# A change to a kernel

A Trainium2 kernel in raw Bass. Each change is traced through the code before it is run; then its result is given, and at the end why.

## The inputs

From the reference program:

~~~python
D_MODEL = 1024
BATCH = 1
SEQ = 512
DEPTH = 1
GDN_HEADS = 8
GDN_DK = 128
GDN_DV = 128
SSD_HEADS = 16
SSD_HEADDIM = 64
SSD_GROUPS = 2
SSD_STATE = 128
CONV_K = 4
CHUNK = 64
D_FF = 2816
FFN_CONV_K = 3
EPS = 1e-6
GDN_QK = GDN_HEADS * GDN_DK
GDN_V = GDN_HEADS * GDN_DV
SSD_D = SSD_HEADS * SSD_HEADDIM
SSD_BC = SSD_GROUPS * SSD_STATE
SSD_HPG = SSD_HEADS // SSD_GROUPS
MIX_WIDTH = GDN_V + SSD_D
GDN_CONV_CH = 2 * GDN_QK + GDN_V
SSD_CONV_CH = SSD_D + 2 * SSD_BC
IN_SPLITS = (GDN_QK, GDN_QK, GDN_V, GDN_V, GDN_HEADS, GDN_HEADS,
             SSD_D, SSD_D, SSD_BC, SSD_BC, SSD_HEADS)
D_IN_PROJ = sum(IN_SPLITS)
DEPTH_2 = 2
Q_BLOCK = 128
NORM_EPS = 1e-6
SB_HEADS = 8
SB_HEAD_DIM = 64
SB_WIDTH = SB_HEADS * SB_HEAD_DIM
POOL_WINDOWS = (2, 4, 8, 16)
POOL_GROUPS = len(POOL_WINDOWS)
POOL_WIDTH = D_MODEL - SB_WIDTH
POOL_GROUP_DIM = POOL_WIDTH // POOL_GROUPS
EVEN_IN_WIDTH = 3 * SB_WIDTH + POOL_WIDTH
EVEN_MIX_WIDTH = SB_WIDTH + POOL_WIDTH
GLA_HEADS = 4
def setup_inputs(seed=0):
    out = dict(first_inputs(seed))
    for name, value in second_inputs(seed + 1).items():
        if name != "x":
            out[name + "_2"] = value
    return out
def setup_inputs(seed=0):
    import zlib
    import numpy as np
    out = dict(_drawn_inputs(seed))
    spreads = {}
    factors = {'ffn_conv_b': 2.775,
     'mix_norm_even_2': 5.283,
     'sb_q_gain_2': 8.0,
     'sb_k_gain_2': 8.0,
     'mix_norm_odd_2': 4.386,
     'gla_b_a_2': 26.933,
     'gla_o_gain_2': 23.639,
     'ffn_norm_2': 4.37,
     'ffn_conv_b_2': 8.0}
    for name, (base, spread) in spreads.items():
        noise = np.random.default_rng([zlib.crc32(name.encode()), seed]).standard_normal(out[name].shape)
        drawn = base * np.exp(spread * noise) if base else spread * noise
        out[name] = __import__('jax').numpy.asarray(drawn.astype(out[name].dtype))
    for name, factor in factors.items():
        out[name] = (out[name] * factor).astype(out[name].dtype)
    return out
~~~

## The kernel

This version passes the check below. Parts that the changes do not touch are left out, as marked.

~~~python
from contextlib import ExitStack
import numpy as np
import concourse.bass as bass
from concourse import mybir
F32 = mybir.dt.float32
F32R = mybir.dt.float32r
ALU = mybir.AluOpType
ACT = mybir.ActivationFunctionType
P = 128
S = 512
D = 1024
KD = D // P
F = 2816
KF = F // P
HALF = KF // 2
TILE = 4 * S
# ... lines 17 to 22 stand in the diff
class Columns:
    def __init__(self):
        self.start, self.n = {}, 0
    def add(self, name, n):
        self.start[name] = self.n
        self.n += n
def columns():
    c = Columns()
    for name, n in (("eps", 1), ("g_pre_mix", 8), ("g_post_mix", 8), ("g_pre_ffn", 8), ("g_post_ffn", 8),
                    ("g_even", 8), ("g_odd", 8), ("g_ffn_2", 16), ("ffn", 3 * 44 * 4), ("conv", 24 * 5),
                    ("gdn_norm", 1), ("ssd_conv", 12 * 5), ("ssd_d", 8), ("ssd_norm", 8), ("sb_gain", 2),
                    ("pool_scale", 4), ("gla_b", 4), ("gla_gain", 2),
                    ("rows", 48), ("pool_count", 64)):
        c.add(name, n)
    return c
def program(nc, x_in, w8, w11, par_in, cst_in, small_in, out, plan):
    cols = columns()
    ctx = ExitStack()
    with ctx:
        top = [(nc.sbuf_base + 31) // 32 * 32]
        def fixed(name, shape, dt=F32):
            t = nc.alloc_sbuf_tensor_at(name, shape, dt, offset=top[0])
            top[0] += (4 * shape[1] + 31) // 32 * 32
            return t
        X = fixed("X", [P, KD * S])
        base_h = top[0]
        HH = fixed("HH", [P, KD * S], F32R)
        HL = fixed("HL", [P, KD * S], F32R)
# ... lines 51 to 58 stand in the diff
        assert (base_h - base_w) % LINE == 0
        FREE = top[0] + (base_h - top[0]) % LINE
        TMP = nc.sbuf_usable_end - 6 * TILE
        TMP -= (TMP - base_h) % LINE
        def place(name, n, offset, dt=F32):
            assert offset >= FREE and offset + 4 * n <= nc.sbuf_usable_end, name
            return nc.alloc_sbuf_tensor_at(name, [P, n], dt, offset=offset)
        ident, ones, upper, lower, halves = (cst[:, k * P:(k + 1) * P] for k in range(5))
        neg_lower, neg_ones, hidden = (cst[:, k * P:(k + 1) * P] for k in range(12, 15))
        level = [cst[:, (5 + k) * P:(6 + k) * P] for k in range(7)]
        def col(name, k=0, n=1):
            c = cols.start[name] + k
            return par[:, c:c + n]
        def dcol(name, k):
            return par[:, bass.ds(k + cols.start[name], 1)]
        def tile(t, k):
            return t[:, k * S:(k + 1) * S]
        def dtile(t, k):
            return t[:, bass.ds(k * S, S)]
        sq = [place(f"sq{j}", S, TMP + j * TILE) for j in range(2)]
        hn = [place(f"hn{j}", S, TMP + (2 + j) * TILE) for j in range(2)]
        ln = place("ln", S, TMP + 4 * TILE)
        rs = place("rs", S, TMP + 5 * TILE)
        squares = place("squares", KD * S, FREE + 24 * TILE)
        taps = [place(f"taps{j}", S, TMP + j * TILE) for j in range(4)]
# ... lines 84 to 93 stand in the diff
        sems = {}
        def sem(name):
            if name not in sems:
                sems[name] = ctx.enter_context(nc.semaphore(name))
            return sems[name]
        params_in, small_loaded, x_loaded = sem("params_in"), sem("small_loaded"), [sem(f"x_loaded{j}") for j in range(KD // 2)]
        raw_in = [sem(f"raw_in{j}") for j in range(RAW)]
        w_hi_ready, w_lo_ready = sem("w_hi_ready"), sem("w_lo_ready")
        unit_done = sem("unit_done")
        acc_read = sem("acc_read")
        sq_ready, sq_summed, rms_ready = sem("sq_ready"), sem("sq_summed"), sem("rms_ready")
        sq_added = sem("sq_added")
        hn_ready, hh_ready, h_ready = sem("hn_ready"), sem("hh_ready"), sem("h_ready")
        tap_ready, conv_step = sem("tap_ready"), sem("conv_step")
        silu_ready, prod_ready, fh_ready, f_ready = (sem(n) for n in ("silu_ready", "prod_ready", "fh_ready", "f_ready"))
        scaled = sem("scaled")
        x_ready = sem("x_ready")
        ln_ready = sem("ln_ready")
        out_stored = sem("out_stored")
        NORM_COLUMNS, ALL_PARAMS = 9, 16 * 9
        assert cols.start["eps"] == 0 and cols.start["g_pre_mix"] == 1
        def log_exp(act):
            nc.scalar.preload_act_table_set("natural_log_exp_and_others")
        def load_units(sp, src, n0, u0, count):
            kt = src.shape[2] // P
            def group(n0, u0, size, i):
                for j in range(size):
                    u, unit = u0 + j, n0 + j if i is None else i * RAW + (n0 + j)
                    if u >= RAW:
                        sp.wait_ge(w_lo_ready, at(u - RAW + 1, i, RAW))
                    sp.dma_start(raw[u % RAW][:, 0:kt * P],
                                 src[bass.ds(unit, 1), :, :].rearrange("a p c -> p (a c)")
                                 ).then_inc(raw_in[u % RAW], 16)
            head = count % RAW + (RAW if u0 == 0 else 0)
            group(n0, u0, head, None)
            with sp.Fori(0, (count - head) // RAW) as i:
                group(n0 + head, u0 + head, RAW, i)
        def split_hi(act, u, i, per, kt, first=None, behind=SPLIT):
            hi = whi[u % SPLIT] if first is None else first[0]
            act.wait_ge(raw_in[u % RAW], at(16 * (u // RAW + 1), i, 16 * per // RAW))
            if u >= behind and first is None:
                act.wait_ge(unit_done, at(u - behind + 1, i, per))
            nc.scalar.activation(hi[:, 0:kt * P], raw[u % RAW][:, 0:kt * P], ACT.Copy).then_inc(w_hi_ready, 1)
        def split_lo(dve, u, i, per, kt, first=None, behind=SPLIT):
            hi, lo = (whi[u % SPLIT], wlo[u % SPLIT]) if first is None else first
            dve.wait_ge(w_hi_ready, at(u + 1, i, per))
            nc.vector.tensor_tensor(lo[:, 0:kt * P], raw[u % RAW][:, 0:kt * P],
                                    hi[:, 0:kt * P].bitcast(F32), ALU.subtract).then_inc(w_lo_ready, 1)
        def last_splits(split, eng, u, j, kt, nxt):
            if nxt is None:
                split(eng, u, None, 0, kt)
            elif j == 2:
                for m in range(2):
                    split(eng, u + m, None, 0, kt, nxt[m])
            else:
                split(eng, u + 1, None, 0, kt, None, 2 * SPLIT)
        def next_splits(split, eng, c):
            split(eng, c["u"] + 3, None, 0, KD, None, 2 * SPLIT)
            if c["fan"] == 3:
                split(eng, c["u"] + 4, None, 0, KD)
        def accum(c, j):
            spare = c["spare"]
            return spare[j] if j < len(spare) else acc[(c["t"] + j) % 2]
        def busy(out, w, n):
            for _ in range(n):
                nc.tensor.matmul(out[:, :], w[:, 0:P], w[:, 0:S], start=True, stop=True)
        def fan(pe, c, hi, lo, ready, after=None):
            u0, n = c["u"], c["fan"]
            w = [c["first"][j] if j < 2 else (whi[(u0 + j) % SPLIT], wlo[(u0 + j) % SPLIT]) for j in range(n)]
            pe.wait_ge(w_lo_ready, u0 + n)
            for k in range(KD):
                pe.wait_ge(ready[0], ready[1] + k + 1)
                for j in range(n):
                    a, (wh, wl) = c["spare"][j], (x[:, k * P:(k + 1) * P] for x in w[j])
                    nc.tensor.matmul(a[:, :], wh, tile(hi, k), start=k == 0, stop=False)
                    nc.tensor.matmul(a[:, :], wh, tile(lo, k), start=False, stop=False)
                    last = nc.tensor.matmul(a[:, :], wl, tile(hi, k), start=False, stop=k == KD - 1)
                    if k == KD - 1:
                        last.then_inc(unit_done, 1)
                if after and k in after:
                    after[k]()
        def multiply(pe, u, t, i, per, per_t, kt, hi, lo, start=True, stop=True, ready=None, part=None, c=None):
            w, a, m = u % SPLIT, acc[t % 2], None
            if c and u - c["u"] < len(c["spare"]) + 2:
                m = u - c["u"]
                a = accum(c, m)
            if not part:
                pe.wait_ge(w_lo_ready, at(u + 1, i, per))
                if m is not None:
                    pe.wait_ge(acc_read, c["t"])
                elif start and t >= 2:
                    pe.wait_ge(acc_read, at(t - 1, i, per_t))
            for k in range(kt) if part is None else range(kt * part // 4, kt * (part + 1) // 4):
                if ready:
                    pe.wait_ge(ready[0], ready[1] + k + 1)
                wh, wl = whi[w][:, k * P:(k + 1) * P], wlo[w][:, k * P:(k + 1) * P]
                nc.tensor.matmul(a[:, :], wh, tile(hi, k), start=start and k == 0, stop=False)
                nc.tensor.matmul(a[:, :], wh, tile(lo, k), start=False, stop=False)
                last = nc.tensor.matmul(a[:, :], wl, tile(hi, k), start=False, stop=stop and k == kt - 1)
            if part in (None, 3):
                last.then_inc(unit_done, 1)
        def rms_act(act, summed, r, width):
            act.wait_ge(sq_summed, summed)
            nc.scalar.activation(ln[:, :], ss[:, :], ACT.Ln, scale=1.0 / width, bias=col("eps")).then_inc(ln_ready, 1)
            act.wait_ge(ln_ready, r + 1)
            nc.scalar.activation(rs[:, :], ln[:, :], ACT.Exp, scale=-0.5).then_inc(rms_ready, 1)
        def norm_pe(pe, c):
            pe.wait_ge(params_in, 32)
# ... lines 202 to 209 stand in the diff
        def norm_act(act, c, made):
            for k in range(KD):
                act.wait_ge(*made(k))
                square(act, c, tile(X, k), k, sq, hn[0])
            split_hi(act, 0, None, 0, KD, early[0])
            act.wait_ge(params_in, 32)
            rms_act(act, c["ssum"] + 1, c["rms"], D)
            split_hi(act, 1, None, 0, KD, early[1])
            for k in range(KD):
                act.wait_ge(hn_ready, c["hn"] + k + 1)
                nc.scalar.activation(tile(HH, k), tile(normed_x, k), ACT.Copy).then_inc(hh_ready, 1)
            split_hi(act, 2, None, 0, KD, None, 2 * SPLIT)
        def norm_dve(dve, c, gain):
            for k in range(1, KD):
                dve.wait_ge(sq_ready, c["sq"] + k + 1)
                if k > 1:
                    dve.wait_ge(sq_added, c["add"] + k - 1)
                nc.vector.tensor_tensor(hn[0][:, :], hn[0][:, :], sq[k % 2][:, :], ALU.add).then_inc(sq_added, 1)
            split_lo(dve, 0, None, 0, KD, early[0])
            dve.wait_ge(params_in, 32)
            dve.wait_ge(rms_ready, c["rms"] + 1)
            for k in range(KD + 1):
                if k < KD:
                    nc.vector.scalar_tensor_tensor(out=tile(normed_x, k), in0=tile(X, k), scalar=col(gain[0], gain[1] + k),
                                                   in1=rs[:, :], op0=ALU.mult, op1=ALU.mult).then_inc(hn_ready, 1)
                if k:
                    dve.wait_ge(hh_ready, c["hh"] + k)
                    nc.vector.tensor_tensor(tile(HL, k - 1), tile(normed_x, k - 1), tile(HH, k - 1).bitcast(F32),
                                            ALU.subtract).then_inc(h_ready, 1)
                if k == 1:
                    split_lo(dve, 1, None, 0, KD, early[1])
            split_lo(dve, 2, None, 0, KD)
        POOLED = 4
        def later_act(act, c, gain, made):
            for k in range(KD):
                act.wait_ge(*made(k))
                nc.scalar.activation(tile(HH, k), tile(X, k), ACT.Copy, scale=col(gain[0], gain[1] + k)).then_inc(hh_ready, 1)
                nc.scalar.activation(tile(squares, k), tile(X, k), ACT.Square).then_inc(sq_ready, 1)
            next_splits(split_hi, act, c["next"])
            rms_act(act, c["ssum"] + KD - POOLED + 1, c["rms"], D)
        def ahead_act(act, c, gain, made, k):
            act.wait_ge(*made(k))
            nc.scalar.activation(tile(HH, k), tile(X, k), ACT.Copy, scale=col(gain[0], gain[1] + k)).then_inc(hh_ready, 1)
# ... lines 253 to 269 left out
        def tail_act(act, c, gain, made):
            ahead_act(act, c, gain, made, KD - 1)
            last_splits(split_hi, act, c["next"]["u"] + 1, 3, KD, c["next"]["first"])
            next_splits(split_hi, act, c["next"])
            rms_act(act, c["ssum"] + 2, c["rms"], D)
        def later_low(dve, c, gain, k):
            dve.wait_ge(hh_ready, c["hh"] + k + 1)
            nc.vector.scalar_tensor_tensor(out=tile(HL, k), in0=tile(X, k), scalar=col(gain[0], gain[1] + k),
                                           in1=tile(HH, k).bitcast(F32), op0=ALU.mult,
# ... lines 279 to 323 left out
        def up_act(act, c):
            u0, t0, p0 = c["u"], c["t"], c["pair"]
            def body(g, i):
                def n(base, per):
                    return at(base + per * g, i, per)
                for j in range(4):
                    u, p = u0 + 4 * g + j, p0 + 2 * g + j // 2
                    act.wait_ge(unit_done, n(u0 + j + 1, 4))
                    if g or j == 3:
                        split_hi(act, u + 2, i, 4, HALF if g == KF // 2 - 1 and j >= 2 else KD)
# ... lines 334 to 350 left out
        def up_dve(dve, c):
            u0, t0 = c["u"], c["t"]
            def body(g, i):
                def n(base, per):
                    return at(base + per * g, i, per)
                for j in range(4):
                    scale(dve, c, 4 * g + j, i, 4)
                    if g or j == 3 or (j == 2 and c["fan"] == 2):
                        split_lo(dve, u0 + 4 * g + j + 2, i, 4, HALF if g == KF // 2 - 1 and j >= 2 else KD)
                    a = accum(c, 4 * g + j)
                    k = n((c["ffn"] * 2 * KF + j) * 4, 16)
                    w = (lambda m: col("ffn", k + m)) if i is None else (lambda m: dcol("ffn", k + m))
                    dve.wait_ge(tap_ready, n(c["tap"] + j + 1, 4))
                    nc.vector.scalar_tensor_tensor(out=taps[j][:, 1:S], in0=a[:, 0:S - 1], scalar=w(1),
                                                   in1=taps[j][:, 1:S], op0=ALU.mult,
                                                   op1=ALU.add).then_inc(conv_step, 1)
                    dve.wait_ge(conv_step, n(c["conv"] + j + 1, 4))
                    nc.vector.scalar_tensor_tensor(out=taps[j][:, 2:S], in0=a[:, 0:S - 2], scalar=w(0),
                                                   in1=taps[j][:, 2:S], op0=ALU.mult,
                                                   op1=ALU.add).then_inc(acc_read, 1)
            groups(dve, KF // 2, body, 2)
        def up_pool(pool, c):
            t0, p0 = c["t"], c["pair"]
            def body(g, i):
                def n(base, per):
                    return at(base + per * g, i, per)
                for b in range(2):
                    pool.wait_ge(silu_ready, n(p0 + b + 1, 2))
                    pool.wait_ge(acc_read, n(t0 + 2 * b + 2, 4))
                    nc.gpsimd.tensor_tensor(taps[2 * b][:, :], taps[2 * b][:, :], taps[2 * b + 1][:, :],
                                            ALU.mult).then_inc(prod_ready, 1)
                    pool.wait_ge(fh_ready, n(p0 + b + 1, 2))
                    pair = n(b, 2)
                    o, h = (tile(FL, pair), tile(FH, pair)) if i is None else (dtile(FL, pair), dtile(FH, pair))
                    nc.gpsimd.tensor_tensor(o, taps[2 * b][:, :], h.bitcast(F32), ALU.subtract).then_inc(f_ready, 1)
            groups(pool, KF // 2, body, 2)
        def up_pe(pe, c):
            u0, t0 = c["u"], c["t"]
            def body(g, i):
                if g == 0:
                    first_units(pe, c)
                for j in range(4):
                    m = 4 * g + j
                    if m >= c["fan"]:
                        multiply(pe, u0 + m, t0 + m, i, 4, 4, KD, HH, HL, c=None if i is not None else c)
            groups(pe, KF // 2, body, 2)
        def first_units(pe, c):
            if c["norm"]["ahead"]:
                fan(pe, c, HH, HL, (h_ready, c["h"] - KD), {KD - 2: lambda: squares_pe(pe, c["norm"], hn[0])})
# ... lines 400 to 406 stand in the diff
            u0, t0 = c["u"], c["t"]
            per = 4 // units
            def body(g, i):
                for j in range(4):
                    h = j % units
                    multiply(pe, u0 + 4 * g + j, t0 + per * g + j // units, i, 4, per, kt,
                             hi[h] if isinstance(hi, tuple) else hi[:, h * kt * S:(h + 1) * kt * S],
                             lo[h] if isinstance(lo, tuple) else lo[:, h * kt * S:(h + 1) * kt * S],
                             start=h == 0, stop=h == units - 1,
                             ready=(ready[0], ready[1] + h * kt) if g == 0 and j < max(units, begun) else None,
                             part=3 if g == 0 and j < begun else None)
                    if first and g == 0 and j == 0:
                        first()
                    if square and g == 2 * units - 1 and j == 2:
                        squares_pe(pe, c, hn[0])
            groups(pe, 2 * units, body)
            if square:
                last_square_pe(pe, c, sq)
        def back_act(act, c, kt, units, kt_next, y=None, ahead=None):
            log_exp(act)
            def body(g, i):
                for j in range(4):
                    act.wait_ge(unit_done, at(c["u"] + 4 * g + j + 1, i, 4))
                    k = 4 * g // units + j // units
                    if y and j % 2:
                        square(act, c, acc[(c["t"] + k) % 2][:, :], k, sq, hn[0])
                    u, last = c["u"] + 4 * g + j + 2, g == 2 * units - 1 and j >= 2
                    if last and ahead and j == 3:
                        continue
                    if last and kt_next:
                        last_splits(split_hi, act, u, j, kt_next, c["next_first"])
                    elif not last:
                        split_hi(act, u, i, 4, kt)
                    if ahead and (j + 1) % units == 0:
                        ahead_act(act, *ahead, k)
            groups(act, 2 * units, body, 2 * units - 1 if y or ahead else 1)
        def back_dve(dve, c, kt, units, kt_next, dst=None, ahead=None):
            per = 4 // units
            def body(g, i):
# ... lines 446 to 465 left out
        GH, GC, CH = 4, 8, 64
        off = [FREE]
        def scratch(name, tiles):
            t = place(name, tiles * S, off[0])
            off[0] += tiles * TILE
# ... lines 471 to 475 left out
        gla_decay = place("gla_decay", GH * GC, FREE + 43 * TILE)
        gla_abs, gla_min, gla_cum, gla_exp0, gla_exp1 = (place(n, S, TMP + k * TILE) for k, n in
                                                         enumerate(("gla_abs", "gla_min", "gla_cum", "gla_exp0", "gla_exp1")))
        gla_exp = [gla_exp0, gla_exp1]
        gla_sq = [place(f"gla_sq{j}", S, FREE + j * TILE) for j in range(8)]
        gla_rs = [place(f"gla_rs{j}", S, at) for j, at in enumerate((FREE + 16 * TILE, FREE + 17 * TILE, TMP, TMP + TILE))]
        PH, PL = place("PH", KD * S, FREE + 8 * TILE, F32R), place("PL", KD * S, FREE + 34 * TILE, F32R)
# ... lines 483 to 561 left out
        def gla_dve(dve, c):
            u0, t0 = c["u"], c["t"]
            def lo(j):
# ... lines 565 to 571 left out
            lo(0)
            dve.wait_ge(g_reset, 2)
            for h in range(GH):
                lo(K0 + h)
# ... lines 576 to 593 left out
            for j in range(2 * GH):
                lo(V0 + j)
# ... lines 596 to 598 left out
            for h in range(GH):
                lo(Q0 + h)
# ... lines 601 to 627 left out
            for j in range(KD - 2):
                lo(R0 + j)
# ... lines 630 to 634 left out
            for k in range(KD):
                if k == 4:
                    low(k - 1)
                    lo(R0 + KD - 2)
# ... lines 639 to 666 left out
        def gla_pe(pe, c):
            u0, t0 = c["u"], c["t"]
            def mult(j):
                multiply(pe, u0 + j, t0 + j, None, 0, 0, KD, HH, HL, c=c)
# ... lines 671 to 709 left out
            def keys_values(i):
# ... lines 711 to 714 left out
                for h in range(GH):
                    for m in range(2):
                        lo = CH * m
                        last = nc.tensor.matmul(bank[2 * m + h // 2][:, (h % 2) * 256:(h % 2 + 1) * 256],
                                                gla_ktok[lo:lo + CH, h * S + i * P:h * S + (i + 1) * P],
                                                gla_vtok[lo:lo + CH, i * D + h * 256:i * D + (h + 1) * 256],
# ... lines 721 to 726 left out
            for j in range(2 * GH):
                if j == 2 * GH - 2:
                    head_sums(0)
                    head_sums(1)
                    for part in range(4):
                        multiply(pe, u0 + R0 + j, t0 + R0 + j, None, 0, 0, KD, HH, HL, c=c, part=part)
# ... lines 733 to 742 left out
        off[0] = FREE
        NP, HD = 4, 64
        MH = place("MH", KD * S, off[0], F32R)
        ML = place("ML", KD * S, off[0] + KD * TILE, F32R)
        off[0] += 2 * KD * TILE
# ... lines 748 to 756 left out
        sb_qgain = place("sb_qgain", 1, TMP - 32)
        sb_rs, sb_ln = scratch("sb_rs", 1), scratch("sb_ln", 1)
        b_const, b_hi, b_bound, b_lo = (sem("sb_" + n) for n in ("constants_ready", "high_ready", "bounded_ready", "low_ready"))
        off[0] += TILE
        sb_cr = place("sb_cr", S, off[0] - TILE, F32R)
        ident_r, neg_lower_r, neg_ones_r, hidden_r = (sb_cr[:, k * P:(k + 1) * P] for k in range(4))
        off[0] += TILE
        assert off[0] <= TMP
        sb_f, sb_r = (place(n, 28 * S, FREE + 16 * TILE, dt) for n, dt in (("sb_f", F32), ("sb_r", F32R)))
# ... lines 766 to 865 left out
        def sb_dve(dve, c):
            u0, t0 = c["u"], c["t"]
            def lo(j):
# ... lines 869 to 897 left out
            for j in range(3):
                lo(j)
            turned(0)
            lo(3)
            turned(1)
            turned(2)
            for j in range(4):
                lo(4 + j)
# ... lines 906 to 911 left out
            lo(8)
# ... lines 913 to 915 left out
            lo(9)
# ... lines 917 to 988 left out
        def sb_pe(pe, c):
            u0, t0 = c["u"], c["t"]
            def mult(j):
                multiply(pe, u0 + j, t0 + j, None, 0, 0, KD, HH, HL, c=c)
# ... lines 993 to 1042 left out
                for kb in range(4):
                    for j in range(2):
                        h, r = 2 * i + j, slice(HD * j, HD * j + HD)
                        last = nc.tensor.matmul(bank[4][r, span(kb)], sb_vtok[:, kb * S + h * HD:kb * S + (h + 1) * HD],
                                                of_block(sb_f, W_AT, (j, kb)), start=kb == 0, stop=kb == 3, skip_group_check=True)
                last.then_inc(b_o, 1)
            def turn_v(j):
                pe.wait_ge(acc_read, t0 + j + 1)
                if j >= 2:
                    pe.wait_ge(b_vcopied, j - 1)
                turn(pe, bank[j % 2], tile(sb_vf, j % 2)).then_inc(b_vturned, 1)
            first_units(pe, c)
            mult(3)
            turn_v(0)
            for j in range(4):
                mult(4 + j)
                if j == 0:
                    turn_v(1)
                    turn_v(2)
                if j == 1:
                    turn_v(3)
                if j >= 2:
                    project_pool(j - 2)
            mult(8)
            project_pool(2)
            mult(9)
            sum_qk(0)
            project_pool(3)
            mult(10)
            sum_qk(1)
            pe.wait_ge(b_vcopied, 4)
            pe.wait_ge(b_const, 2)
            def later_unit(u):
                if u < 16:
                    if u >= 12:
                        pe.wait_ge(b_ln, u - 9)
                    mult(u)
            nxt = c["project"]
            def begin(m, part):
                if part == 0:
# ... lines 1083 to 1089 stand in the diff
                later_unit(11 + 2 * i)
                if last:
                    begin(0, 2)
                if i:
                    values(i - 1)
                sums(i, SUMMED[0:3])
                if last:
                    begin(1, 0)
                    begin(1, 1)
                sums(i, SUMMED[3:7])
                if not last:
                    sum_qk(2 + 2 * i)
                sums(i, SUMMED[7:8])
                if not last:
                    sum_qk(3 + 2 * i)
                later_unit(12 + 2 * i)
                if i == NP - 2:
                    begin(0, 0)
                    begin(0, 1)
            values(NP - 1)
            begin(1, 2)
        NC, NH = S // P, 8
        off[0] = FREE
        def scratch1(name, n, dt=F32):
            t = place(name, n * S, off[0], dt)
            off[0] += n * TILE
            assert off[0] <= FREE + 32 * TILE
            return t
        O = place("O", 8 * S, FREE + 32 * TILE)
        DL = place("DL", 8 * S, FREE + 32 * TILE, F32R)
        DH = place("DH", 8 * S, FREE + 40 * TILE, F32R)
        Y1 = place("Y1", 8 * S, FREE + 24 * TILE)
        sq1 = [place(f"sq1_{j}", S, FREE + (20 + j) * TILE) for j in range(2)]
        tab0 = FREE + 48 * TILE
        t_soft, t_ld, t_exp = (place(n, k, tab0 + 4 * o) for n, k, o in (
            ("t_soft", 128, 0), ("t_ld", 96, 128), ("t_exp", 288, 224)))
        t_nbe, t_beta, t_neg, t_sum, t_negsum = (raw[0][:, KD * P + o:KD * P + o + k] for k, o in (
            (32, 0), (32, 32), (24, 64), (32, 88), (32, 120)))
        conv_out = scratch1("conv_out", 4)
        l_tab, l_arg, l_soft = (place("l_" + n, S, FREE + k * TILE) for k, n in enumerate(("tab", "arg", "soft")))
# ... lines 1130 to 1192 left out
        def begin_pe(pe, c):
            for k in range(KD):
# ... lines 1195 to 1202 left out
                for m in range(2):
                    a, (wh, wl) = bank[3 + m], (x[:, k * P:(k + 1) * P] for x in early[m])
                    if k == 0:
                        pe.wait_ge(w_lo_ready, m + 1)
                    nc.tensor.matmul(a[:, :], wh, tile(HH, k), start=k == 0, stop=False)
                    nc.tensor.matmul(a[:, :], wh, tile(HL, k), start=False, stop=False)
                    last = nc.tensor.matmul(a[:, :], wl, tile(HH, k), start=False, stop=k == KD - 1)
                    if k == KD - 1:
                        last.then_inc(unit_done, 1)
        def chunk_sums_pe(pe):
            pe.wait_ge(a_dve, 4)
            for k, m in enumerate((upper, ones, lower)):
                nc.tensor.matmul(bank[1][:, 96 * k:96 * k + 96], m, t_ld[:, :], start=True, stop=True).then_inc(a_pe, 1)
        def at_tile(name, k, n=1):
            return place(name, n * S, FREE + k * TILE)
# ... lines 1218 to 1235 left out
        AM, QK, QD, KN = (at_tile("l_" + n, 8 + 8 * k, 8) for k, n in enumerate(("am", "qk", "qd", "kn")))
        conv_q, conv_k = [at_tile(f"l_q{j}", 40 + j) for j in range(2)], [at_tile(f"l_k{j}", 42 + j) for j in range(2)]
        l_sq, l_rs = [at_tile(f"l_sq{j}", 44 + j) for j in range(2)], [at_tile(f"l_rs{j}", 46 + j) for j in range(2)]
        l_qn, l_gb, l_e, l_eu, l_eg = (at_tile("l_" + n, 3 + k) for k, n in enumerate(("qn", "gb", "e", "eu", "eg")))
        l_blk, l_tmp, l_inv = at_tile("l_blk", 0, 2), at_tile("l_tmp", 2), small
        conv_v, l_z = at_tile("l_v", 40), [at_tile(f"l_z{j}", 42 + 2 * j) for j in range(2)]
        l_xt = [at_tile(f"l_xt{j}", k) for j, k in enumerate((45, 41, 43))]
        l_x, l_m, l_yt, l_small, l_t, l_vb, l_kd = (at_tile("l_" + n, k) for n, k in (
            ("x", 46), ("m", 47), ("yt", 5), ("small", 6), ("t", 7), ("vb", 3), ("kd", 4)))
        l_ors = place("l_ors", S, tab0 + 512 * 4)
# ... lines 1246 to 1254 left out
        BATCHES = ((0, 1, 2), (3, 4, 5), (6, 7))
        BATCH_AT = (0, 64, 0)
# ... lines 1257 to 1285 left out
        def prep_act(act, c):
# ... lines 1287 to 1297 left out
            split_hi(act, u0 + 4, None, 0, KD, None, 2 * SPLIT)
            tables_act(act)
            beta_act(act)
            for h in range(1, NH + 1):
# ... lines 1302 to 1310 left out
                for k, (conv, n) in enumerate(((conv_q, 1), (conv_k, 2))):
                    act.wait_ge(acc_read, t0 + 2 * p + n + 1)
                    nc.scalar.activation(conv[p % 2][:, :], conv[p % 2][:, :], ACT.Silu).then_inc(s_step, 1)
                for k, conv in enumerate((conv_q, conv_k)):
# ... lines 1315 to 1428 left out
        def prep_pe(pe, c):
            def unit(n, part=None):
                multiply(pe, c["u"] + n, n % 2 if n in (3, 4) else c["t"] + n, None, 0, 0, KD, HH, HL, part=part)
# ... lines 1432 to 1668 left out
        def heads_pe(pe, c):
            def unit(n, part):
                multiply(pe, c["u"] + n, c["t"] + n, None, 0, 0, KD, HH, HL, part=part)
# ... lines 1672 to 1783 left out
            multiply(pe, c["u"] + 36, c["t"] + 36, None, 0, 0, KD, HH, HL)
        def load_l1(sp, c):
            place_of = [4 * h + j for h in range(NH) for j in (1, 2)] + [3, 4, 7] + [
                4 * h + j for k in range(NH - 2) for h, j in ((k + 1, 4), (k + 2, 3))] + [4 * (NH - 1) + 4] + list(range(33, 53))
            def block_rows(h):
                batch = next(b for b in range(3) if h in BATCHES[b])
                first = BATCH_AT[batch] + 16 * BATCHES[batch].index(h)
                return slice(first, first + 16)
# ... lines 1792 to 1817 left out
            for n, k in enumerate(place_of, 1):
# ... lines 1819 to 1916 left out
        def rest_pe(pe, c, k, part=None):
            u, t, _ = unit_counts(c, k)
            multiply(pe, u, t, None, 0, 0, KD, HH, HL, part=part)
        def ssd_act(act, c):
# ... lines 1921 to 1926 left out
            def chunks(g, first):
                log_exp(act)
                decays(4 * g)
                for k in range(NC):
                    if k < NC - 1:
                        decays(4 * g + k + 1)
                    rest_act(act, c, first + k)
# ... lines 1934 to 1937 left out
                for k in range(NC):
                    rest_silu(act, c, first + k, d_zs)
# ... lines 1940 to 1966 left out
            def high(g):
                for k in range(4):
                    act.wait_ge(d_o, 4 * g + k + 1)
                    nc.scalar.activation(tile(HH, 4 * g + k), sd_x[g][k], ACT.Copy).then_inc(hh_ready, 1)
# ... lines 1971 to 1978 left out
        def ssd_dve(dve, c):
# ... lines 1980 to 1994 left out
            def chunks(g, first):
                masked(g, 0)
                steps(g, 0)
                for k in range(NC):
# ... lines 1999 to 2023 left out
                    rest_dve(dve, c, first + k)
# ... lines 2025 to 2060 left out
            def low(g):
                for k in range(4 * g, 4 * g + 4):
                    dve.wait_ge(hh_ready, c["hh"] + 8 + k + 1)
                    nc.vector.tensor_tensor(tile(HL, k), sd_x[g][k % 4], tile(HH, k).bitcast(F32), ALU.subtract).then_inc(h_ready, 1)
# ... lines 2065 to 2101 left out
        def ssd_pe(pe, c):
# ... lines 2103 to 2121 left out
            def chunks(g, first):
                for k in range(NC):
# ... lines 2124 to 2126 left out
                    else:
                        rest_pe(pe, c, first, 0)
                        rest_pe(pe, c, first, 1)
                        if g:
                            rest_pe(pe, c, first, 2)
# ... lines 2132 to 2137 left out
                    if k:
                        rest_pe(pe, c, first + k, 0)
                        rest_pe(pe, c, first + k, 1)
                    if k or g == 0:
                        rest_pe(pe, c, first + k, 2)
                    if k == 0:
                        rest_pe(pe, c, first, 3)
# ... lines 2145 to 2161 left out
                    if k:
                        rest_pe(pe, c, first + k, 3)
# ... lines 2164 to 2181 left out
        total1 = place("total1", S, FREE + 22 * TILE)
        def mix_acc(c, k):
            return bank[k - 1] if k in (2, 3) else acc[(c["t"] + k) % 2]
        def mix_act(act, c):
            log_exp(act)
            for m, (k, h) in enumerate(MIX):
# ... lines 2188 to 2197 left out
        def mix_dve(dve, c):
            for m, (k, h) in enumerate(MIX):
# ... lines 2200 to 2210 left out
        def mix_pe(pe, c):
            for m, (k, h) in enumerate(MIX):
                u, w, a = c["u"] + m, (c["u"] + m) % SPLIT, mix_acc(c, k)
# ... lines 2214 to 2216 left out
                hi, lo = ((DH, DL), (HH, HL))[h]
                for j in range(KD):
                    if m in (0, 4):
                        pe.wait_ge(h_ready, c["h"] - 2 * KD + h * KD + j + 1)
                    wh, wl = whi[w][:, j * P:(j + 1) * P], wlo[w][:, j * P:(j + 1) * P]
                    nc.tensor.matmul(a[:, :], wh, tile(hi, j), start=h == 0 and j == 0, stop=False)
                    nc.tensor.matmul(a[:, :], wh, tile(lo, j), start=False, stop=False)
                    last = nc.tensor.matmul(a[:, :], wl, tile(hi, j), start=False, stop=h == 1 and j == KD - 1)
                last.then_inc(unit_done, 1)
                if m == 1:
                    ssd_sums(pe, 1)
                if m == len(MIX) - 2:
                    squares_pe(pe, c, total1)
            last_square_pe(pe, c, sq1)
        def load_mix(sp, c):
            for m, (k, h) in enumerate(MIX):
                u = c["u"] + m
                sp.wait_ge(w_lo_ready, u - RAW + 1)
                sp.dma_start(raw[u % RAW][:, 0:KD * P], w8[c["w8"] + 2 * k + h:c["w8"] + 2 * k + h + 1, :, :].rearrange(
                    "a p c -> p (a c)")).then_inc(raw_in[u % RAW], 16)
        def l1_act(act, c):
            act.wait_ge(params_in, ALL_PARAMS)
            tables_in_act(act, c)
            prep_act(act, c)
            heads_act(act, c)
            ssd_act(act, c)
        def l1_dve(dve, c):
            dve.wait_ge(params_in, ALL_PARAMS)
            prep_dve(dve, c)
            heads_dve(dve, c)
            ssd_dve(dve, c)
        def l1_pool(pool, c):
            prep_pool(pool, c)
            heads_pool(pool, c)
            ssd_pool(pool, c)
        def l1_pe(pe, c):
            prep_pe(pe, c)
            heads_pe(pe, c)
            ssd_pe(pe, c)
        SPARE = {"up": (1, 2, 3, 4, 5), "sb": (2, 3, 4, 5), "gla": (4, 5, 2, 3)}
        FIRST = {("project1", None): 1, ("down", True): 0, ("project", "MH"): 2, ("down", False): 0, ("project", "HH"): 0}
        n = dict(next_first=None, u=-1, t=0, sq=0, rms=0, hn=0, h=0, ffn=0, pair=0, scaled=0, ssum=0, add=0, hh=0, tap=0, conv=0, x=0, w8=0, w11=0)
        made = lambda k: (x_loaded[k // 2], 16)
        stages = []
        LATER = (("sq", KD), ("ssum", KD - POOLED + 1), ("add", POOLED - 1), ("rms", 1), ("hh", KD), ("h", KD))
        AHEAD = (("sq", KD), ("ssum", 2), ("add", KD - 2), ("rms", 1), ("hh", KD), ("h", KD))
        for at_, (kind, arg) in enumerate(plan):
            c = dict(n)
            if kind in SPARE:
# ... lines 2266 to 2271 stand in the diff
                stages.append((kind, arg, c, made))
                for key, more in (("sq", KD), ("ssum", 1), ("add", KD - 1), ("rms", 1), ("hn", KD), ("hh", KD), ("h", KD)):
                    n[key] += more
            elif kind == "later":
                stages.append((kind, arg, c, made))
                stages[-2][2]["norms"] = (c, arg, made)
                c["ahead"] = True
                for key, more in AHEAD:
                    n[key] += more
                n["norm"] = c
            elif kind == "post":
                for key, more in (("rms", 1), ("hn", KD), ("x", KD)):
                    n[key] += more
                made = lambda k, x0=c["x"]: (x_ready, x0 + k + 1)
                later = dict(n)
                later["ahead"] = False
                n["norm"] = later
                stages.append((kind, arg, c, (Y1 if plan[at_ - 1][0] == "project1" else Y, later, made)))
                for key, more in LATER:
                    n[key] += more
            elif kind == "up":
                stages.append((kind, arg, c, None))
                for key, more in (("u", 2 * KF), ("t", 2 * KF), ("w8", 2 * KF), ("ffn", 1), ("pair", KF), ("scaled", 2 * KF),
                                  ("tap", 2 * KF), ("conv", 2 * KF)):
                    n[key] += more
            elif kind == "gla":
                stages.append((kind, arg, c, None))
                for key, more in (("u", 25), ("t", 25), ("w8", 25), ("scaled", 25), ("hn", KD), ("hh", KD), ("h", KD)):
                    n[key] += more
            elif kind == "l1":
                stages.append((kind, arg, c, None))
                for key, more in (("u", 53), ("t", 53), ("w8", 53), ("hh", 2 * KD), ("h", 2 * KD)):
                    n[key] += more
            elif kind == "project1":
                stages.append((kind, arg, c, at_ == len(plan) - 2))
                for key, more in (("u", 2 * KD), ("t", KD), ("w8", 2 * KD), ("sq", KD), ("ssum", 2), ("add", KD - 2)):
                    n[key] += more
            elif kind == "sb":
                stages.append((kind, arg, c, None))
                for key, more in (("u", 16), ("t", 16), ("w8", 16), ("scaled", 16), ("hn", KD), ("hh", KD), ("h", KD)):
                    n[key] += more
            elif kind == "project":
                stages[-1][2]["project"] = c
                stages.append((kind, arg, c, at_ == len(plan) - 1))
# ... lines 2316 to 2318 left out
            elif kind == "down":
                stages.append((kind, arg, c, at_ == len(plan) - 1))
# ... lines 2321 to 2325 left out
        def _(sp):
# ... lines 2327 to 2332 left out
            for kind, arg, c, _ in stages:
# ... lines 2334 to 2353 left out
        def _(act):
            log_exp(act)
            for kind, arg, c, more in stages:
# ... lines 2357 to 2374 left out
                elif kind == "down":
                    back_act(act, c, HALF, 2, None if more else KD, Y if arg else None, c.get("norms"))
        @block.vector
        def _(dve):
            for kind, arg, c, more in stages:
                if kind == "norm":
                    norm_dve(dve, c, arg)
                elif kind == "later":
                    later_low(dve, c, arg, KD - 1)
                    last_splits(split_lo, dve, c["next"]["u"] + 1, 3, KD, c["next"]["first"])
# ... lines 2385 to 2399 left out
                elif kind == "down":
                    back_dve(dve, c, HALF, 2, None if more else KD, Y if arg else None, c.get("norms") and c["norms"][:2])
        @block.gpsimd
        def _(pool):
# ... lines 2404 to 2421 left out
        def _(pe):
            for kind, arg, c, more in stages:
# ... lines 2424 to 2435 left out
                elif kind == "project":
                    back_pe(pe, c, KD, 1, *((PH, PL) if arg == "HH" else (MH, ML)), (h_ready, c["h"] - KD),
                            begun=2 if arg == "MH" else 0)
                elif kind == "down":
                    back_pe(pe, c, HALF, 2, FH, FL, (f_ready, c["pair"] - KF), square=arg)
# ... lines 2441 to 2448 left out
def constants():
# ... lines 2450 to 2452 left out
    for b in (1, 2, 4, 8, 16, 32, 64):
        parts.append((p // (2 * b) == f // (2 * b)) & (p // b % 2 == 1) & (f // b % 2 == 0))
# ... lines 2455 to 2458 left out
PLAN = [("norm", ("g_pre_mix", 0)), ("l1", None), ("project1", None), ("post", (("g_post_mix", 0), ("g_pre_ffn", 0))),
# ... lines 2460 to 2462 left out
        ("later", ("g_odd", 0)), ("gla", None), ("project", "HH"),
        ("later", ("g_ffn_2", KD)), ("up", 2), ("down", False)]
def kernel(**a):
# ... lines 2466 to 2497 left out
    q, k, v, z, b_a, a_a, z_s, x_s, b_s, c_s, dt_s = np.split(
        a["w_in"], np.cumsum([D, D, D, D, 8, 8, D, D, 2 * P, 2 * P]), axis=1)
    first = [np.concatenate([b_a, a_a, dt_s, np.zeros((D, P - 32), np.float32)], axis=1)]
    first += [tile_of(w, h) for h in range(8) for w in (q, k, v, z)]
    for g in range(2):
        first += [tile_of(b_s, g), tile_of(c_s, g)] + [tile_of(w, 4 * g + j) for w in (x_s, z_s) for j in range(4)]
    q, k, v, pooled = np.split(a["w_in_even_2"], 4, axis=1)
    even = [v, pooled] + [tile_of(w, i) for i in range(4) for w in (q, k)]
    even_out = np.concatenate([a["w_out_even_2"][S:], a["w_out_even_2"][:S]])
    q, k, v, r, low = np.split(a["w_in_odd_2"], [S, 2 * S, 2 * S + D, 2 * S + 2 * D], axis=1)
    odd = [np.pad(low, ((0, 0), (0, P - 16))), k, v, q, r]
    w8 = [np.concatenate(first, axis=1), a["w_out"], pairs(a["w_up"]), np.concatenate(even, axis=1), even_out,
          pairs(ffn_up[0]), np.concatenate(odd, axis=1), a["w_out_odd_2"], pairs(ffn_up[1])]
    arrays = {
        "x": x[0].T.reshape(KD, P, S).transpose(1, 0, 2).reshape(P, -1),
        "w8": np.concatenate([units(w, KD) for w in w8]),
        "w11": np.concatenate([units(w, HALF) for w in (a["w_down"], ffn_down[0], ffn_down[1])]),
# ... lines 2515 to 2522 left out
~~~

## The check

Each version is built for the chip and then run in the instruction-level simulator with its race detector on. The run must end, and the outputs must be finite and agree with the reference within bounds. A version can fail by a data race, a semaphore race, a deadlock, NaN or inf, wrong values, a read of memory that it has not written, or a refusal by the build. The simulator fills memory that was never written with NaN and refuses most reads of bytes that still belong to an earlier tile.

## Change 1, to the kernel above

~~~diff
--- before.py
+++ after.py
@@ -17,6 +17,7 @@
 LINE = 512
 RAW = 4
 SPLIT = 2
+WEIGHTS_AT = (0, 128)
 EPS = 1e-6
 def at(base, i, per):
     return base if i is None else base + per * i
@@ -51,8 +52,13 @@
         Y = nc.alloc_sbuf_tensor_at("Y", [P, KD * S], F32, offset=base_h)
         raw = [fixed(f"raw{j}", [P, HALF * P]) for j in range(RAW)]
         base_w = top[0]
-        whi = [fixed(f"whi{j}", [P, HALF * P], F32R) for j in range(SPLIT)]
-        wlo = [fixed(f"wlo{j}", [P, HALF * P], F32R) for j in range(SPLIT)]
+        split = []
+        for shift in WEIGHTS_AT:
+            top[0] += (base_w + shift - top[0]) % LINE
+            split.append(fixed(f"split{len(split)}", [P, 2 * HALF * P], F32R))
+        def high_low(t, n):
+            return t[:, 0:2 * n:2], t[:, 1:2 * n:2]
+        whi, wlo = zip(*(high_low(t, HALF * P) for t in split))
         par = fixed("par", [P, cols.n])
         cst = fixed("cst", [P, 15 * P])
         small = fixed("small", [P, small_in.shape[1]])
@@ -84,10 +90,10 @@
         FH = place("FH", KF * S, FREE, F32R)
         FL = place("FL", KF * S, FREE + KF * TILE, F32R)
         assert FREE + 2 * KF * TILE <= TMP
-        first_weights = {}
+        first_weights, first_split = {}, {}
         for at0 in (0, 8, 16):
-            first_weights[at0] = [tuple(place(f"first_{n}{at0}_{j}", KD * P, FREE + (at0 + 4 * j + 2 * m) * TILE, F32R)
-                                        for m, n in enumerate(("hi", "lo"))) for j in range(2)]
+            first_split[at0] = [place(f"first{at0}_{j}", 2 * KD * P, FREE + (at0 + 4 * j) * TILE, F32R) for j in range(2)]
+            first_weights[at0] = [high_low(t, KD * P) for t in first_split[at0]]
         acc = [ctx.enter_context(nc.psum_tensor(f"acc{j}", [P, S], F32)) for j in range(2)]
         bank = [ctx.enter_context(nc.psum_tensor(f"bank{j}", [P, S], F32)) for j in range(2, 8)]
         ss = bank[0]
@@ -202,8 +208,7 @@
             pe.wait_ge(sq_added, c["add"] + KD - 1)
             nc.tensor.matmul(ss[:, :], ones, hn[0][:, :], start=True, stop=True).then_inc(sq_summed, 1)
         NARROW = 32
-        early = [tuple(place(f"early_{n}{j}", KD * P, FREE + (24 + 4 * j + 2 * m) * TILE, F32R)
-                       for m, n in enumerate(("hi", "lo"))) for j in range(2)]
+        early = [high_low(place(f"early{j}", 2 * KD * P, FREE + (24 + 4 * j) * TILE, F32R), KD * P) for j in range(2)]
         tab_w = place("tab_w", KD * NARROW, FREE + 17 * TILE)
         normed_x = place("normed_x", KD * S, FREE + 40 * TILE)
         fold = place("fold", NARROW, FREE + 16 * TILE)
@@ -400,7 +405,7 @@
                 last_square_pe(pe, c["norm"], sq)
                 return
             pe.wait_ge(w_lo_ready, c["u"] + 1)
-            busy(c["spare"][0], c["first"][0][0], 18)
+            busy(c["spare"][0], c["first_split"][0], 18)
             fan(pe, c, HH, HL, (h_ready, c["h"] - KD), {KD - 2: lambda: later_pe(pe, c["norm"], POOLED, KD - 1)})
             later_pe(pe, c["norm"], KD - 1)
         def back_pe(pe, c, kt, units, hi, lo, ready, square=False, first=None, begun=0):
@@ -1083,7 +1088,7 @@
                     pe.wait_ge(b_ln, 7 + m)
                 multiply(pe, nxt["u"] + m, nxt["t"] + m, None, 0, 0, KD, MH, ML, ready=(h_ready, nxt["h"] - KD), part=part)
             pe.wait_ge(w_lo_ready, u0 + 12)
-            busy(bank[0], whi[(u0 + 11) % SPLIT], 12)
+            busy(bank[0], split[(u0 + 11) % SPLIT], 12)
             for i in range(NP):
                 last = i == NP - 1
                 scores(i)
@@ -2266,6 +2271,7 @@
                 at0 = 8 * FIRST[plan[at_ - 2]]
                 c["fan"] = 3 if plan[at_ - 1][0] == "post" else 2
                 c["spare"], c["first"] = [bank[b] for b in SPARE[kind]], first_weights[at0]
+                c["first_split"] = first_split[at0]
                 stages[-2][2]["next_first"] = first_weights[at0]
                 n["norm"]["next"] = c
             if kind == "norm":
~~~

### Trace

1. The hunks, in order.
 - `WEIGHTS_AT = (0, 128)` is a new constant.
 - Two tensors `split0` and `split1` of `[P, 2*HALF*P]` F32R replace four `whi`/`wlo` tensors. `high_low` returns even and odd columns as step-2 views, and `whi`, `wlo` become tuples of views.
 - `first_weights[at0]` becomes views of `first{at0}_{j}` of `2*KD*P` columns. `first_split` keeps the whole tensors.
 - `early` becomes views of `early{j}`, likewise.
 - `busy` in `first_units` takes `c["first_split"][0]`, and in `sb_pe` takes `split[(u0 + 11) % SPLIT]`.
 - The planner sets `c["first_split"]`.
 - No semaphore, wait or PSUM bank changes.

2. Shapes of the views. `HALF*P` is 11*128 = 1408, so `t[:, 0:2*n:2]` names columns 0, 2, …, 2814 and `t[:, 1:2*n:2]` names 1, 3, …, 2815: 1408 each. For `KD*P` = 1024 the last columns are 2046 and 2047. `whi[w][:, k*P:(k+1)*P]` with k = 7 takes view columns 896..1023, bytes inside the tensor. With kt = HALF and k = 10 it takes 1280..1407, the exact end. `zip(*(...))` over two pairs gives `whi` = (even of 0, even of 1) and `wlo` = (odd of 0, odd of 1), as `whi[u % SPLIT]` expects.

3. Addresses of the fixed part. Each split tensor is 2816*4 = 11264 bytes = 22*512. For shift 0, `(base_w - top[0]) % LINE` is 0. For shift 128, `(base_w + 128 - base_w - 11264) % 512` is 128. So `split1` starts at base_w + 11392 and everything after moves by 128 bytes. The assert on `base_h - base_w` sees HH, HL and raw only: 16384*2 + 4*5632 = 55296 = 108*512, so it holds.

4. Does the 128 bytes break the space? X, HH and HL take 49152, raw 22528, the splits 22528 + 128, `par` 914 columns or 3680 padded, `cst` 7680: 105696 plus `small`. From FREE, 44 tiles plus the six of TMP are 102400. That makes 208096 plus `small`, rounding and the base, against about 208 KiB or 212992. The width of `small_in` is in left-out lines, so the exact total cannot be formed. FREE is rounded up to 512, so it moves by 0 or 512 only. No printed line shows an overflow; this stays a small open risk.

5. Footprints of the scratch weights. Before, `first` hi was at `at0 + 4j` and lo at `at0 + 4j + 2`, two tiles each. Now one tensor of 2048*4 = 8192 bytes, four tiles, starts at `at0 + 4j`. The union is the same, and so is `early`: 24..27 and 28..31. What does change is that ACT's hi write now touches the two tiles that only DVE's lo write touched before, and this needs an ordering check.

6. Down, at0 = 0. FH fills tiles 0..21; half 0 is tiles 0..10 and half 1 is 11..21. `first` covers 0..7, all in half 0. `back_act` at the last g, j = 2 has waited `unit_done` for `c["u"] + 4*g + 3`, so j = 0, 1, 2 are finished. Only j = 0 and 2 read half 0; j = 3 reads half 1. ACT's write across 0..7 therefore follows the last read, including in the tiles formerly reserved for lo.

7. Project after sb, at0 = 16, over the `sb_f`/`sb_r` span. If `last_splits` runs at its printed g = 1, j = 2, `unit_done` covers the seventh unit, and PE reached that only through `h_ready` for all eight MH/ML tiles. Earlier work that made those tiles precedes the increment. Project after gla uses tiles 0..7, where `gla_sq` lies; `gla_sq` feeds the head sums that precede PH and PL, so the same `h_ready` chain covers it. For project1, at0 = 8, the `mix_act` and ssd lines are left out; the printed part shows no live tensor at 8..15 then, and no verdict rests on it.

8. Do the interleaved halves of one slot collide? Take an ordinary unit u. `split_hi` waits `unit_done` at u - 1, meaning unit u - 2 with the same slot is done, and that unit's matmuls waited `w_lo_ready` at u - 1. So both old halves are written and read before ACT touches the even words. DVE then waits `w_hi_ready` at u + 1, reads the even words and writes the odd ones. PE waits `w_lo_ready` at u + 1. The three engines take turns, even if a detector counted the whole span rather than single words.

9. The `behind=2 * SPLIT` path: unit u0 + 2 goes to its slot after `unit_done` at u0 - 1, that is, unit u0 - 2. Units u0 and u0 + 1 live in `first`, so the previous owner of that slot is indeed u0 - 2. This closes.

10. `busy` now reads 512 contiguous words of the whole tensor, 256 hi and 256 lo. Could it read unwritten lo words? In `first_units` the line before is `pe.wait_ge(w_lo_ready, c["u"] + 1)`, which counts the lo of unit `c["u"]`, the one in `first[0]`. In `sb_pe` it is `pe.wait_ge(w_lo_ready, u0 + 12)`, which counts unit u0 + 11, in slot `(u0 + 11) % SPLIT`. KD units fill words 0..2047, so 0..511 are all defined.

11. Can that slot be overwritten during `busy`? Unit u0 + 13 needs `unit_done` at u0 + 12, which comes from `later_unit(11)`, issued on PE after `busy`; MATMULs complete in program order. The output bank is overwritten later by a `start=True` product; `busy`'s target is unchanged.

12. Operand rules. ACT writes F32R with an 8-byte step, and DVE reads F32 and writes F32R with the same step; starts are multiples of 4, which satisfies the Trainium skill's SBUF operand alignment. The element step lies in the free dimension and dim 0 is still one row per partition. The stationary operand has a step of 2 elements; the Trainium skill's TensorE page describes packed or strided weight reads, and its FWL column-step limit is far above 2. It does not say that fp32r weights must be dense. The `.bitcast(F32)` keeps the element size, so the step needs no rescaling. DVE's two inputs both start at partition 0.

13. Names. `split` as a list meets `last_splits(split, ...)` and `next_splits(split, ...)`, where it is only a parameter; `sb_pe` has no printed local of that name. `c["first_split"]` is set in the same `if kind in SPARE` block as `c["first"]`, so every `first_units` caller has it. Tensor names `split0`, `first8_1` and `early0` are distinct.

14. Values: hi is still the F32R copy of raw, and lo is raw minus hi; `fan`, `begin_pe` and `multiply` slice by view columns, so the products are the same numbers. No fault was found. The riskiest new access is `busy` reading lo words, closed by the `w_lo_ready` waits directly above each call; next are the strided fp32r stationary operand and the 128 extra bytes. The forecast is a pass.

Verdict before the run: it passes the check (chance of passing: 79 in 100).

### Result

The version passed the check. It also gave the right result on a Trainium2 chip.

## Why change 1 passed

A near version failed with a data race:

~~~text
RaceCondition: Single-core race (core 0)
WRITE(HH_50) without proper synchronization with prior op READ(HH_50) which is PE instruction #2376, but this WRITE is only synchronized with PE instructions through #2358.
Prior Instruction I-10440 :  PE Matmult out=[dt.float32@bank3_set:[[512, 128], [1, 512]]] in=[dt.float32r@HH_50_set:[[4096, 128], [1, 512]], dt.float32r@first8_0_77_set:[[2048, 128], [2, 128]]] start_tensor_calc=True stop_tensor_calc=True tile_size=(128, 128) tile_position=(0, 0) 
[cut]
~~~

From that version to this one:

~~~diff
--- before.py
+++ after.py
@@ -91,8 +91,8 @@
         FL = place("FL", KF * S, FREE + KF * TILE, F32R)
         assert FREE + 2 * KF * TILE <= TMP
-        first_weights = {}
+        first_weights, first_split = {}, {}
         for at0 in (0, 8, 16):
-            first_weights[at0] = [high_low(place(f"first{at0}_{j}", 2 * KD * P, FREE + (at0 + 4 * j) * TILE, F32R), KD * P)
-                                  for j in range(2)]
+            first_split[at0] = [place(f"first{at0}_{j}", 2 * KD * P, FREE + (at0 + 4 * j) * TILE, F32R) for j in range(2)]
+            first_weights[at0] = [high_low(t, KD * P) for t in first_split[at0]]
         acc = [ctx.enter_context(nc.psum_tensor(f"acc{j}", [P, S], F32)) for j in range(2)]
         bank = [ctx.enter_context(nc.psum_tensor(f"bank{j}", [P, S], F32)) for j in range(2, 8)]
@@ -163,5 +163,5 @@
         def busy(out, w, n):
             for _ in range(n):
-                nc.tensor.matmul(out[:, :], w[:, 0:P], tile(HH, 0), start=True, stop=True)
+                nc.tensor.matmul(out[:, :], w[:, 0:P], w[:, 0:S], start=True, stop=True)
         def fan(pe, c, hi, lo, ready, after=None):
             u0, n = c["u"], c["fan"]
@@ -406,5 +406,5 @@
                 return
             pe.wait_ge(w_lo_ready, c["u"] + 1)
-            busy(c["spare"][0], c["first"][0][0], 18)
+            busy(c["spare"][0], c["first_split"][0], 18)
             fan(pe, c, HH, HL, (h_ready, c["h"] - KD), {KD - 2: lambda: later_pe(pe, c["norm"], POOLED, KD - 1)})
             later_pe(pe, c["norm"], KD - 1)
@@ -1089,5 +1089,5 @@
                 multiply(pe, nxt["u"] + m, nxt["t"] + m, None, 0, 0, KD, MH, ML, ready=(h_ready, nxt["h"] - KD), part=part)
             pe.wait_ge(w_lo_ready, u0 + 12)
-            busy(bank[0], whi[(u0 + 11) % SPLIT], 12)
+            busy(bank[0], split[(u0 + 11) % SPLIT], 12)
             for i in range(NP):
                 last = i == NP - 1
@@ -2272,4 +2272,5 @@
                 c["fan"] = 3 if plan[at_ - 1][0] == "post" else 2
                 c["spare"], c["first"] = [bank[b] for b in SPARE[kind]], first_weights[at0]
+                c["first_split"] = first_split[at0]
                 stages[-2][2]["next_first"] = first_weights[at0]
                 n["norm"]["next"] = c
~~~

The easiest place to break is `busy`, which makes PE read an operand that the surrounding waits must cover. `busy(c["spare"][0], c["first_split"][0], 18)` follows `pe.wait_ge(w_lo_ready, c["u"] + 1)`, so hi and lo of that first unit are written. `busy` reads only `w[:, 0:P]` and `w[:, 0:S]` of that tensor. `fan` on PE then reads the same weights before its `unit_done`, and `up_act` waits on `unit_done`; the Trainium skill's TensorE page states that MATMULs complete in program order.

The near version's `busy` took `tile(HH, 0)` as moving operand. The message fits: `bank3` is `bank[1]`, `SPARE["up"][0]`; `first8_0` is the stationary weight, with step 2. The write was ordered through PE #2358, the read is #2376, and the gap of 18 is exactly the `busy` count, which points to its last matmul.

The writer is not named. Likely it is `later_act`'s `nc.scalar.activation(tile(HH, k), ...)`, whose `act.wait_ge(*made(k))` waits on `x_ready`, not on PE's filler reads. The rule, from the message: a write must be synchronized with a prior read of the same memory. Taking `w[:, 0:S]` as the moving operand keeps HH out of `busy`; passing the whole split tensor makes those columns contiguous.

The trace in hindsight. The forecast was right. Step 10 decided it: both `w_lo_ready` waits cover the words that `busy` reads. Step 11 followed a later overwrite only for `split`; for `first_split` it is closed by `fan` behind `busy` on PE and its `unit_done`. The space sum in step 4 recounts to 208096 and was left open because `small`'s width is unprinted; the build settles it. Step 12's support for strided weights came from a row that excludes FP32; the simulator and the chip result settle the strided fp32r operand for this kernel. Step 7 leaned partly on left-out lines, for the `h_ready` chain and for project1; the pass agrees with it.

To carry over. When filler matmuls change operands, list every later writer of each tensor they read and find the wait that orders it after the filler, as well as checking that the words were written first.
